# A change to a kernel

A Trainium2 kernel in Tile for eight cores. Each change is traced through the code before it is run; then its result is given, and at the end why.

## The inputs

From the reference program:

~~~python
D_MODEL = 2048
BATCH = 1
SEQ = 256
DEPTH = 2
HEAD_DIM = 64
N_Q_HEADS = 16
N_KV_HEADS = 4
GQA_GROUP = N_Q_HEADS // N_KV_HEADS
ATTN_WIDTH = N_Q_HEADS * HEAD_DIM
KV_WIDTH = N_KV_HEADS * HEAD_DIM
WINDOW = 128
BLOCK = 128
SSM_WIDTH = D_MODEL // 2
SSM_GROUP_CH = 16
SSM_GROUPS = SSM_WIDTH // SSM_GROUP_CH
SSM_STATE = 64
DT_MIN = 1e-3
DT_MAX = 1e-1
D_FF = -(-8 * D_MODEL // (3 * 256)) * 256
OFF_Q = 0
OFF_K = OFF_Q + ATTN_WIDTH
OFF_V = OFF_K + KV_WIDTH
OFF_U = OFF_V + KV_WIDTH
OFF_G = OFF_U + SSM_WIDTH
IN_WIDTH = OFF_G + 2 * D_MODEL
RMS_EPS = 1e-6
kernel_name = "hybrid_swa_sink_s5_gated_block"
~~~

The reference program's inputs, by name, type and shape, before any split over the cores:

~~~text
x: bfloat16 [1, 256, 2048]
norm_mix_g: bfloat16 [2, 2048]
w_in: bfloat16 [2, 2048, 6656]
gate_bias: bfloat16 [2, 4096]
q_norm_g: bfloat16 [2, 64]
k_norm_g: bfloat16 [2, 64]
attn_sinks: bfloat16 [2, 16]
ssm_lambda_re: bfloat16 [2, 64, 64]
ssm_lambda_im: bfloat16 [2, 64, 64]
ssm_log_dt: bfloat16 [2, 64]
ssm_b_re: bfloat16 [2, 64, 64, 16]
ssm_b_im: bfloat16 [2, 64, 64, 16]
ssm_c_re: bfloat16 [2, 64, 16, 64]
ssm_c_im: bfloat16 [2, 64, 16, 64]
ssm_d: bfloat16 [2, 1024]
ssm_glu_w: bfloat16 [2, 1024, 1024]
ssm_glu_b: bfloat16 [2, 1024]
w_attn_branch: bfloat16 [2, 1024, 2048]
w_ssm_branch: bfloat16 [2, 1024, 2048]
w_out: bfloat16 [2, 2048, 2048]
norm_ffn_g: bfloat16 [2, 2048]
w_ffn_in: bfloat16 [2, 2048, 11264]
w_ffn_out: bfloat16 [2, 5632, 2048]
~~~

## The kernel

This version passes the check below. Parts that the changes do not touch are left out, as marked.

~~~python
import contextlib
import math
import numpy as np
import ml_dtypes
import concourse.bass as bass
from concourse import mybir
F32 = mybir.dt.float32
BF = mybir.dt.bfloat16
HF = mybir.dt.float16
I32 = mybir.dt.int32
ALU = mybir.AluOpType
AF = mybir.ActivationFunctionType
AX = mybir.AxisListType
ALL8 = ("core_a", "core_b", "hbm")
GROUPS = [list(range(8))]
EPS = 1e-6
# ... lines 17 to 44 left out
def _consts():
    p = np.arange(128)
    t = np.arange(256)
    tv = np.broadcast_to(np.arange(128, dtype=np.float32), (128, 128))
    tm = np.broadcast_to((np.arange(128) > 0).astype(np.float32), (128, 128))
    rowmask = (p[:, None] // 32 == np.arange(4)[None]).astype(np.float32)
    parity = ((p[:, None] // 16) % 2 == np.arange(2)[None]).astype(np.float32)
    half = (p[:, None] // 64 == np.arange(2)[None]).astype(np.float32)
    dist = (p[:, None] - (t[None] - 128)).astype(np.float32)
# ... lines 54 to 62 left out
def kernel(tc, ins, outs):
    nc = tc.nc
    V, S, G, PE, SY = nc.vector, nc.scalar, nc.gpsimd, nc.tensor, nc.sync
    out = outs[0]
    cf, cb, csl = _consts()
    d_f = nc.inline_tensor(cf, name="c_f32")
    d_b = nc.inline_tensor(cb, name="c_bf16")
    d_sl = nc.inline_tensor(csl, name="c_slopes")
    NF = cf.shape[1]
    es = contextlib.ExitStack()
    with es:
        cpool = es.enter_context(tc.tile_pool(name="const", bufs=1))
        wpool = es.enter_context(tc.tile_pool(name="wts", bufs=1))
        apool = es.enter_context(tc.tile_pool(name="acts", bufs=1))
        ps_mm = es.enter_context(tc.psum_pool(name="psmm", bufs=5))
        ps_sm = es.enter_context(tc.psum_pool(name="pssm", bufs=3))
        pid = SY.partition_id()
        pid_g = G.partition_id()
        def ct(shape, dt, name):
            return cpool.tile(shape, dt, name=name)
        def at(shape, dt, tag, bufs):
            return apool.tile(shape, dt, name=tag, tag=tag, bufs=bufs)
        def mmps():
            return ps_mm.tile([128, 512], F32, name="mm", tag="mm")
        def smps(shape, dt):
# ... lines 88 to 93 stand in the diff
        cbt = ct([128, 640], BF, "cbt")
        SY.dma_start(out=cbt[:], in_=d_b[:, :])
        ident = cbt[:, 0:128]
        ident16 = ct([128, 128], HF, "ident16")
        V.tensor_copy(ident16[:], ident)
        ident32 = ct([128, 128], F32, "ident32")
        V.tensor_copy(ident32[:], ident)
        cmask = cbt[:, 128:640].rearrange("p (j c) -> p j c", j=4)
        W = [dict(), dict()]
        wq = []
        DEPTH_Q = 3
        def wdma(dst, src):
            i = SY.dma_start(out=dst, in_=src)
            if len(wq) >= DEPTH_Q:
                tc.add_manual_dep(i.ins, wq[-DEPTH_Q].ins.name,
                                  mybir.DependencyInfo(mybir.DependencyClass.Sync, mybir.DependencyReason.DATA),
                                  reason="weight queue depth")
            wq.append(i)
        def load_uv(l):
            wi = ins["w_in"][l].rearrange("(k p) c -> p k c", p=128)
            wA = W[l]["A"] = wpool.tile([128, 16, 192], BF, name="wA")
            for ks in (slice(0, 8), slice(8, 16)):
                wdma(wA[:, ks, 0:128], wi[:, ks, bass.ds(pid * 128 + 1536, 128)])
                wdma(wA[:, ks, 128:192], wi[:, ks, bass.ds((pid // 2) * 64 + 1280, 64)])
        def load_qk(l):
            wi = ins["w_in"][l].rearrange("(k p) c -> p k c", p=128)
            wQ = W[l]["Q"] = wpool.tile([128, 16, 192], BF, name="wQ")
            for ks in (slice(0, 8), slice(8, 16)):
                wdma(wQ[:, ks, 0:128], wi[:, ks, bass.ds(pid * 128, 128)])
                wdma(wQ[:, ks, 128:192], wi[:, ks, bass.ds((pid // 2) * 64 + 1024, 64)])
        def load_glu(l):
            gl = W[l]["glu"] = wpool.tile([128, 8, 128], BF, name="wglu")
            wdma(gl[:], ins["ssm_glu_w"][l].rearrange("(k p) c -> p k c", p=128))
        def load_gates(l):
            wi = ins["w_in"][l].rearrange("(k p) c -> p k c", p=128)
            wG = W[l]["G"] = wpool.tile([128, 16, 512], BF, name="wG")
            for ks in (slice(0, 8), slice(8, 16)):
                for a in range(2):
                    wdma(wG[:, ks, a * 256:a * 256 + 256], wi[:, ks, bass.ds(pid * 256 + 2560 + 2048 * a, 256)])
        def load_branch(l):
            for nm, src in (("ab", "w_attn_branch"), ("sb", "w_ssm_branch")):
                t = W[l][nm] = wpool.tile([128, 8, 256], BF, name="w" + nm)
                wdma(t[:], ins[src][l].rearrange("(k p) c -> p k c", p=128))
            t = W[l]["out"] = wpool.tile([128, 16, 256], BF, name="wout")
            for ks in (slice(0, 8), slice(8, 16)):
                wdma(t[:, ks], ins["w_out"][l].rearrange("(k p) c -> p k c", p=128)[:, ks])
        def load_ffn(l):
            wf = ins["w_ffn_in"][l].rearrange("(k p) c -> p k c", p=128)
            ch = W[l]["f"] = []
            for ci, (c0, cw) in enumerate(((0, 256), (256, 256), (512, 192))):
                halves = []
                for q in range(2):
                    t = wpool.tile([128, 8, 2, cw], BF, name=f"wf{ci}{q}")
                    for a in range(2):
                        wdma(t[:, :, a, :], wf[:, 8 * q:8 * q + 8, bass.ds(pid * FF + DFF * a + c0, cw)])
                    halves.append(t)
                ch.append(halves)
            wo = ins["w_ffn_out"][l]
            fo = W[l]["fo"] = []
            for k0, kn in ((0, 2), (2, 2), (4, 1)):
                t = wpool.tile([128, kn, 2048], BF, name=f"wfo{k0}")
                wdma(t[:], wo[128 * k0:128 * (k0 + kn)].rearrange("(k p) c -> p k c", p=128))
                fo += [t[:, i] for i in range(kn)]
# ... lines 157 to 163 stand in the diff
        gnf = ct([128, 2, 2, 2], F32, "gnf")
        V.tensor_copy(gnf[:], gn[:])
        xres = [ct([128, 256], F32, f"xres{h}") for h in range(2)]
        for h in range(2):
            V.tensor_copy(xres[h][:], xb_in[:, h])
        def bcast(stream, dst, src, **kw):
            with tc.collective(replica_groups=GROUPS, shared_outs=[dst], sems=1, stream=stream) as cc:
                inc = cc.remote_dma_broadcast_einops(dst, src, remote_sem=cc.sems[0], **kw)
                cc.wait_inc(cc.sems[0], inc if isinstance(inc, int) else 16, acquire=[dst])
        XG = {}
        XL = {}
        def send_x(h, which, l):
            pay = at([128, 258], HF, f"pay{h}", 1)
            junk = at([128, 256], HF, "junk", 1)
            sp = at([128, 1], F32, "sp", 2)
            S.activation(junk[:], xres[h][:], AF.Square, accum_out=sp[:])
            V.tensor_scalar(sp[:], sp[:], 1.0 / 2048.0, EPS / 8.0, ALU.mult, ALU.add)
            pb = pay[:, 256:258].bitcast(BF)
            V.tensor_copy(pb[:, 0:1], sp[:])
            V.tensor_tensor(pb[:, 1:2], sp[:], pb[:, 0:1], ALU.subtract)
            tp = smps([128, 2, 128], F32)
            for f in range(2):
                PE.transpose(tp[:, f], xres[h][:, 128 * f:128 * f + 128], ident32[:])
# ... lines 187 to 202 stand in the diff
            xm = at([128, n], F32, tag + "_x", 2)
            yi = y[:].bitcast(I32)
            V.tensor_scalar(yi, x[:].bitcast(I32), 1, None, ALU.logical_shift_right)
            V.tensor_scalar(xm[:], x[:], -0.5, None, ALU.mult)
            V.tensor_scalar(yi, yi, -1.0, 1597463007.0, ALU.mult, ALU.add)
            for _ in range(3):
                if n == 1:
                    V.scalar_tensor_tensor(t[:], y[:], xm[:], y[:], ALU.mult, ALU.mult)
                else:
                    V.tensor_tensor(t[:], y[:], y[:], ALU.mult)
                    V.tensor_tensor(t[:], t[:], xm[:], ALU.mult)
                V.scalar_tensor_tensor(y[:], t[:], 1.5, y[:], ALU.add, ALU.mult)
            return y
        def rstd_of(h, tag):
            xg = XG[h]
            ss = at([128, 1], F32, f"ss{h}", 2)
            V.tensor_reduce(ss[:], xg[:, :, 256:258].bitcast(BF), AX.XY, ALU.add)
# ... lines 220 to 251 stand in the diff
        pv = ct([128, 4, 2], BF, "pv")
        G.dma_start(out=pv[:, 0], in_=ins["ssm_d"][:, :].rearrange("l c -> c l"))
        G.dma_start(out=pv[:, 1], in_=ins["ssm_glu_b"][:, :].rearrange("l c -> c l"))
        for g in range(2):
            G.dma_start(out=pv[64 * g:64 * g + 64, 2], in_=ins["q_norm_g"][:, :].rearrange("l d -> d l"))
            G.dma_start(out=pv[64 * g:64 * g + 64, 3], in_=ins["k_norm_g"][:, :].rearrange("l d -> d l"))
        sk = ct([128, 2, 2], BF, "sk")
        G.dma_start(out=sk[:], in_=ins["attn_sinks"][:, :].unsqueeze(0).to_broadcast([128, 2, 2]))
        gbias = ct([128, 2, 2, 256], BF, "gbias")
        for a in range(2):
            G.dma_start(out=gbias[:, :, a, :],
# ... lines 263 to 268 stand in the diff
        lr = lamf[:, 0].rearrange("p l j -> p (l j)")
        li = lamf[:, 1].rearrange("p l j -> p (l j)")
        ld = lamf[:, 2].rearrange("p l j -> p (l j)")
        def pt(name):
            return ct([128, 8], F32, name)
        dtt, mag, f0, sn, sh = pt("dtt"), pt("mag"), pt("f0"), pt("sn"), pt("sh")
        t0, t1, t2, t3, fr, fi = pt("t0"), pt("t1"), pt("t2"), pt("t3"), pt("fr"), pt("fi")
        S.activation(dtt[:], ld, AF.Exp)
        V.tensor_tensor(t0[:], lr, dtt[:], ALU.mult)
        S.activation(mag[:], t0[:], AF.Exp)
        V.tensor_tensor(t1[:], li, dtt[:], ALU.mult)
        V.tensor_scalar(t1[:], t1[:], INV2PI, None, ALU.mult)
        V.tensor_scalar(t2[:], t1[:], MAGIC, MAGIC, ALU.add, ALU.subtract)
        V.tensor_tensor(f0[:], t1[:], t2[:], ALU.subtract)
        S.activation(sn[:], f0[:], AF.Sin, scale=TWO_PI)
        S.activation(sh[:], f0[:], AF.Sin, scale=PI_)
        mc, ms_ = pt("mc"), pt("ms128")
        def frac(dst, tmp, src):
            V.tensor_scalar(tmp, src, MAGIC, MAGIC, ALU.add, ALU.subtract)
            V.tensor_tensor(dst, src, tmp, ALU.subtract)
        def rot128():
            V.tensor_scalar(t1[:], f0[:], 128.0, None, ALU.mult)
            frac(t1[:], t2[:], t1[:])
            S.activation(ms_[:], t1[:], AF.Sin, scale=TWO_PI)
            S.activation(mc[:], t1[:], AF.Sin, scale=PI_)
            V.tensor_tensor(mc[:], mc[:], mc[:], ALU.mult)
            V.tensor_scalar(mc[:], mc[:], -2.0, 1.0, ALU.mult, ALU.add)
            V.tensor_tensor(mc[:], mc[:], mag[:], ALU.mult)
            V.tensor_tensor(ms_[:], ms_[:], mag[:], ALU.mult)
        def tables(l):
            F = at([128, 4, 128], F32, "m1", 1)
            N = at([128, 4, 128], F32, "m2", 1)
            for j in range(4):
                V.tensor_scalar(F[:, j], tv, f0[:, 4 * l + j:4 * l + j + 1], None, ALU.mult)
            frac(F[:], N[:], F[:])
            sinT = ct([128, 4, 128], BF, f"sinT{l}")
            cosT = ct([128, 4, 128], BF, f"cosT{l}")
            S.activation(N[:], F[:], AF.Sin, scale=PI_)
            S.activation(sinT[:], F[:], AF.Sin, scale=TWO_PI)
            S.activation(N[:], N[:], AF.Square)
            V.tensor_scalar(cosT[:], N[:], -2.0, 1.0, ALU.mult, ALU.add)
            P[l]["sin"], P[l]["cos"] = sinT, cosT
        def coeffs():
# ... lines 312 to 328 left out
        pvf = ct([128, 4, 2], F32, "pvf")
        kg8 = ct([128, 2], F32, "kg8")
        nsk = ct([128, 2, 2], F32, "nsk")
        bias = ct([128, 2, 256], F32, "bias")
        hgb = ct([128, 2], F32, "hgb")
        def misc_prep():
            V.tensor_copy(pvf[:], pv[:])
            V.tensor_scalar(kg8[:], pvf[:, 3], 8.0, None, ALU.mult)
            V.tensor_scalar(nsk[:], sk[:], -1.0, None, ALU.mult)
            for h in range(2):
                V.scalar_tensor_tensor(bias[:, h], dist, slope[:, h:h + 1], maskb, ALU.mult, ALU.add)
            V.tensor_scalar(hgb[:], pvf[:, 1], 0.5, None, ALU.mult)
        def layer_prep(l):
# ... lines 342 to 366 left out
            for ri in range(2):
                tp = smps([128, 128], BF)
                PE.transpose(tp[:], bbp[:, ri].rearrange("p j h -> p (j h)"), ident)
                bt = at([128, 4, 128], BF, f"BT{ri}", 1)
                V.tensor_tensor(bt[:], tp[:].unsqueeze(1).to_broadcast([128, 4, 128]),
                                rowmask.unsqueeze(2).to_broadcast([128, 4, 128]), ALU.mult)
                p["BT"].append(bt)
            cts = []
            for ri in range(2):
                cp = at([128, 2, 64], BF, "cp", 2)
                for g in range(2):
                    V.tensor_scalar(cp[:, g], cc_in[:, ri, l], parity[:, g:g + 1], None, ALU.mult)
                tp = smps([128, 128], BF)
                PE.transpose(tp[:], cp[:].rearrange("p g q -> p (g q)"), ident)
                for sgn in ((1.0, -1.0) if ri == 0 else (-1.0,)):
                    c = at([128, 4, 128], BF, f"CT{ri}{int(sgn > 0)}", 1)
                    V.scalar_tensor_tensor(c[:], tp[:].unsqueeze(1).to_broadcast([128, 4, 128]), sgn, cmask,
                                           ALU.mult, ALU.mult)
                    cts.append(c)
            p["Cr"], p["nCr"], p["nCi"] = cts
            dd = at([128, 128], BF, "dd", 1)
            V.tensor_scalar(dd[:], ident, pvf[:, 0, l:l + 1], None, ALU.mult)
            p["D"] = dd
        vpad = [[ct([128, 192], HF, f"vpad{b}_{q}") for b in range(2)] for q in range(2)]
# ... lines 391 to 502 stand in the diff
                for j in range(4):
                    PE.matmul(bp[:, j], p["BT"][ri][:, j], uT[:], start=True, stop=True)
                S.activation(bu[:, ri], bp[:], AF.Copy)
            m1 = at([128, 2, 4, 128], BF, "m1", 1)
            m2 = at([128, 2, 4, 128], BF, "m2", 1)
            for ri in range(2):
                V.tensor_tensor(m1[:, ri], bu[:, ri], p["cos"][:], ALU.mult)
                V.tensor_tensor(m2[:, ri], bu[:, ri], p["sin"][:], ALU.mult)
            bp_ = at([128, 2, 4, 128], BF, "bprime", 1)
            V.tensor_tensor(bp_[:, 0], m1[:, 0], m2[:, 1], ALU.add)
            V.tensor_tensor(bp_[:, 1], m1[:, 1], m2[:, 0], ALU.subtract)
            if h == 1:
                c2 = CARRY[l]
                V.tensor_tensor(bp_[:, :, :, 0], bp_[:, :, :, 0], c2[:], ALU.add)
            w = at([128, 2, 4, 128], BF, "wscan", 1)
# ... lines 518 to 523 stand in the diff
                sl = slice(4 * l, 4 * l + 4)
                V.tensor_tensor(c2[:], w[:, :, :, 127], mc[:, sl].unsqueeze(1).to_broadcast([128, 2, 4]), ALU.mult)
# ... lines 526 to 536 stand in the diff
                for j in range(4):
                    PE.matmul(y[:], cm[:, j], src[:, j], start=False, stop=(cm is p["nCr"] and j == 3))
            q = at([128, 128], F32, "gq", 1)
            S.activation(q[:], y[:], AF.Square)
            V.tensor_scalar(q[:], q[:], 0.044715, 1.0, ALU.mult, ALU.add)
            V.tensor_tensor(q[:], q[:], y[:], ALU.mult)
# ... lines 543 to 648 stand in the diff
                        lhs, rhs = actT5[h][:, n // 2], w5[:, 512 * (n % 2):512 * (n % 2) + 512]
                    PE.matmul(ps[:], lhs, rhs, start=(k == 0), stop=(k == 5))
                dst = src[:, 2 * n:2 * n + 2].rearrange("p s c -> p (s c)")
                if n % 2 == 0:
# ... lines 653 to 696 stand in the diff
~~~

## The check

Each version is built for the chip and then run in the instruction-level simulator with its race detector on. The run must end, and the outputs must be finite and agree with the reference within bounds. A version can fail by a data race, a semaphore race, a deadlock, NaN or inf, wrong values, a read of memory that it has not written, or a refusal by the build. The simulator fills memory that was never written with NaN and refuses most reads of bytes that still belong to an earlier tile. Tile gives a tile its slot at its first write; tiles of one tag take their slots in the order in which the code first writes them, while other ready work may be reordered; a deadlock over slots is found when the kernel is built.

## Change 1, to the kernel above

~~~diff
--- before.py
+++ after.py
@@ -88,6 +88,8 @@
             return ps_sm.tile(shape, dt, name="sm", tag="sm")
         xb_in = at([128, 2, 256], BF, "tg0", 1)
         SY.dma_start(out=xb_in[:], in_=ins["x"][0].rearrange("(h p) c -> p h c", p=128))
+        warm = ct([128, 1], F32, "warm")
+        V.memset(warm[:], 0.0)
         gn = ct([128, 2, 2, 2], BF, "gn")
         SY.dma_start(out=gn[:, 0], in_=ins["norm_mix_g"][:, :].rearrange("l (f p) -> p l f", p=128))
         SY.dma_start(out=gn[:, 1], in_=ins["norm_ffn_g"][:, :].rearrange("l (f p) -> p l f", p=128))
@@ -157,7 +159,24 @@
             fo5 = W[l]["fo5"] = wpool.tile([128, 1024], BF, name="wfo5")
             for a in range(2):
                 wdma(fo5[64 * a:64 * a + 64, :], wo[640:704, 1024 * a:1024 * a + 1024])
+        S.activation(warm[:], warm[:], AF.Square)
         load_uv(0)
+        cfa = at([128, 640], F32, "fsrc", 1)
+        SY.dma_start(out=cfa[:], in_=d_f[:, 0:640])
+        tv, dist, maskb = cfa[:, 0:128], cfa[:, 128:384], cfa[:, 384:640]
+        cft = ct([128, NF - 640], F32, "cft")
+        SY.dma_start(out=cft[:], in_=d_f[:, 640:NF])
+        o = 0
+        tm = cft[:, o:o + 128]; o += 128
+        rowmask = cft[:, o:o + 4]; o += 4
+        parity = cft[:, o:o + 2]; o += 2
+        halfm = cft[:, o:o + 2]; o += 2
+        lam = ct([128, 3, 2, 4], BF, "lam")
+        S.dma_start(out=lam[:, 0], in_=ins["ssm_lambda_re"][:, :, :].rearrange("l (j g) p -> (g p) l j", g=2))
+        S.dma_start(out=lam[:, 1], in_=ins["ssm_lambda_im"][:, :, :].rearrange("l (j g) p -> (g p) l j", g=2))
+        ldt = ins["ssm_log_dt"][:, :].rearrange("l (j g) -> g l j", g=2)
+        for g in range(2):
+            S.dma_start(out=lam[64 * g:64 * g + 64, 2], in_=ldt[g].unsqueeze(0).to_broadcast([64, 2, 4]))
         actT5 = [ct([128, 2, 128], HF, f"actT5_{h}") for h in range(2)]
         for h in range(2):
             G.memset(actT5[h][:], 0.0)
@@ -187,16 +206,20 @@
             V.tensor_scalar(pay[:, 0:128], tp[:, 0], gnf[:, which, l, 0:1], None, ALU.mult)
             S.activation(pay[:, 128:256], tp[:, 1], AF.Copy, scale=gnf[:, which, l, 1:2])
             xg = at([128, 8, 258], HF, f"xg{h}", 1)
-            bcast(f"s{h}", xg[:], pay[:], repeat="R p c -> S p R c")
-            XG[h] = xg
-            if which == 0:
-                lo = at([128, 256], HF, "lo", 1)
+            if which == 1:
+                bcast(f"x{h}", xg[:], pay[:], repeat="R p c -> S p R c")
+            else:
+                lo = at([128, 256], HF, f"lo{h}", 1)
                 for f in range(2):
                     V.scalar_tensor_tensor(lo[:, 128 * f:128 * f + 128], tp[:, f], gnf[:, which, l, f:f + 1],
                                            pay[:, 128 * f:128 * f + 128], ALU.mult, ALU.subtract)
                 xl = at([128, 8, 256], HF, f"big{h}", 1)
-                bcast(f"s{h}", xl[:], lo[:], repeat="R p c -> S p R c")
+                with tc.collective(replica_groups=GROUPS, shared_outs=[xg[:], xl[:]], sems=2, stream=f"x{h}") as cc:
+                    for sem, dst, src in ((cc.sems[0], xg, pay), (cc.sems[1], xl, lo)):
+                        cc.remote_dma_broadcast_einops(dst[:], src[:], remote_sem=sem, repeat="R p c -> S p R c")
+                        cc.wait_inc(sem, 16, acquire=[dst[:]])
                 XL[h] = xl
+            XG[h] = xg
         def rsqrt(x, n, tag):
             y = at([128, n], F32, tag, 2)
             t = at([128, n], F32, tag + "_t", 2)
@@ -220,32 +243,14 @@
             return rsqrt(ss, 1, f"{tag}{h}")
         def xstat(h, k):
             return XG[h][:, k // 2, (k % 2) * 128:(k % 2) * 128 + 128]
+        es.enter_context(tc.manual_schedule(engines={mybir.EngineType.PE}))
         for h in range(2):
             send_x(h, 0, 0)
         load_qk(0)
         load_glu(0)
-        load_gates(0)
-        load_branch(0)
-        load_ffn(0)
-        cfa = at([128, 640], F32, "fsrc", 1)
-        G.dma_start(out=cfa[:], in_=d_f[:, 0:640])
-        tv, dist, maskb = cfa[:, 0:128], cfa[:, 128:384], cfa[:, 384:640]
-        cft = ct([128, NF - 640], F32, "cft")
-        G.dma_start(out=cft[:], in_=d_f[:, 640:NF])
-        o = 0
-        tm = cft[:, o:o + 128]; o += 128
-        rowmask = cft[:, o:o + 4]; o += 4
-        parity = cft[:, o:o + 2]; o += 2
-        halfm = cft[:, o:o + 2]; o += 2
-        lam = ct([128, 3, 2, 4], BF, "lam")
-        G.dma_start(out=lam[:, 0], in_=ins["ssm_lambda_re"][:, :, :].rearrange("l (j g) p -> (g p) l j", g=2))
-        G.dma_start(out=lam[:, 1], in_=ins["ssm_lambda_im"][:, :, :].rearrange("l (j g) p -> (g p) l j", g=2))
-        ldt = ins["ssm_log_dt"][:, :].rearrange("l (j g) -> g l j", g=2)
-        for g in range(2):
-            G.dma_start(out=lam[64 * g:64 * g + 64, 2], in_=ldt[g].unsqueeze(0).to_broadcast([64, 2, 4]))
         bb_in = ct([128, 2, 2, 4, 16], BF, "bb_in")
-        G.dma_start(out=bb_in[:, 0], in_=ins["ssm_b_re"][:, :, :, :].rearrange("l (j g) p h -> (g p) l j h", g=2))
-        G.dma_start(out=bb_in[:, 1], in_=ins["ssm_b_im"][:, :, :, :].rearrange("l (j g) p h -> (g p) l j h", g=2))
+        S.dma_start(out=bb_in[:, 0], in_=ins["ssm_b_re"][:, :, :, :].rearrange("l (j g) p h -> (g p) l j h", g=2))
+        S.dma_start(out=bb_in[:, 1], in_=ins["ssm_b_im"][:, :, :, :].rearrange("l (j g) p h -> (g p) l j h", g=2))
         cc_in = ct([128, 2, 2, 64], BF, "cc_in")
         G.dma_start(out=cc_in[:, 0], in_=ins["ssm_c_re"][:, :, :, :].rearrange("l g h p -> (g h) l p"))
         G.dma_start(out=cc_in[:, 1], in_=ins["ssm_c_im"][:, :, :, :].rearrange("l g h p -> (g h) l p"))
@@ -263,6 +268,9 @@
                         in_=ins["gate_bias"][:, bass.ds(pid_g * 256 + 2048 * a, 256)].unsqueeze(0).to_broadcast([128, 2, 256]))
         slope = ct([128, 2], F32, "slope")
         G.dma_start(out=slope[:], in_=d_sl[bass.ds(pid_g, 1), :].to_broadcast([128, 2]))
+        load_gates(0)
+        load_branch(0)
+        load_ffn(0)
         P = [dict(), dict()]
         lamf = ct([128, 3, 2, 4], F32, "lamf")
         V.tensor_copy(lamf[:], lam[:])
@@ -391,112 +399,79 @@
         for q in range(2):
             for b in range(2):
                 G.memset(vpad[q][b][:, 64:128], 0.0)
-        tables(0)
-        coeffs()
-        rot128()
-        misc_prep()
-        layer_prep(0)
-        tables(1)
         ST = {}
-        def s1(l, h):
+        EV = {}
+        LOCK = set()
+        def drive(tasks):
+            t = 0.0
+            dve = 0.0
+            live = []
+            for prio, g in tasks:
+                live.append(dict(g=g, prio=prio, ready=0.0, y=next(g)))
+            while live:
+                best = None
+                for a in live:
+                    y = a["y"]
+                    if any(e not in EV for e in y.get("need", ())):
+                        continue
+                    if y.get("lock") in LOCK:
+                        continue
+                    r = max([a["ready"]] + [EV[e] for e in y.get("need", ())])
+                    if y.get("now"):
+                        key = (-1, 0, a["prio"])
+                    elif r <= t:
+                        key = (0, 0, a["prio"])
+                    else:
+                        key = (1, r, a["prio"])
+                    if best is None or key < best[0]:
+                        best = (key, a, r)
+                assert best is not None, [a["y"] for a in live]
+                _, a, r = best
+                lk = a["y"].get("lock")
+                if lk:
+                    LOCK.add(lk)
+                now = a["y"].get("now")
+                try:
+                    y = next(a["g"])
+                except StopIteration:
+                    live.remove(a)
+                    continue
+                if not now:
+                    t = max(t, r) + y.get("c", 0.0)
+                if y.get("dve"):
+                    dve = max(dve, t + y.get("pre", 0.0)) + y["dve"]
+                    a["ready"] = dve + y.get("lat", 0.0)
+                else:
+                    a["ready"] = t + y.get("lat", 0.0)
+                for e, lat in y.get("set", {}).items():
+                    EV[e] = (a["ready"] if y.get("dve") else t) + lat
+                for u in y.get("unlock", ()):
+                    LOCK.discard(u)
+                a["y"] = y
+        def xk(x, k):
+            return x[:, k // 2, (k % 2) * 128:(k % 2) * 128 + 128]
+        def t_ssm(l, h):
+            yield dict(need=[("X", l, h)])
             st = ST[l, h] = {}
-            r = st["r"] = rstd_of(h, "rm")
+            p = P[l]
+            xg = st["xg"] = XG[h]
+            st["xl"] = XL[h]
             w = W[l]["A"]
             ps = mmps()
             for k in range(16):
-                PE.matmul(ps[:, 0:192], xstat(h, k), w[:, k, 0:192], start=(k == 0), stop=(k == 15))
+                PE.matmul(ps[:, 0:192], xk(xg, k), w[:, k], start=(k == 0), stop=(k == 15))
+            r = st["r"] = rstd_of(h, "rm")
             u = at([128, 128], HF, f"u{h}", 1)
             V.tensor_scalar(u[:], ps[:, 0:128], r[:], None, ALU.mult)
             vp = vpad[l][h]
             S.activation(vp[:].rearrange("p (a d) -> p a d", d=64)[:, 0::2, :],
                          ps[:, 128:192].unsqueeze(1).to_broadcast([128, 2, 64]), AF.Copy, scale=r[:])
-            st["xg"] = XG[h]
-            st["u"] = u
-        def s1q(l, h):
-            st = ST[l, h]
-            w = W[l]["Q"]
-            ps = mmps()
-            for k in range(16):
-                PE.matmul(ps[:, 0:192], xstat(h, k), w[:, k], start=(k == 0), stop=False)
-            xl = XL[h]
-            for k in range(16):
-                PE.matmul(ps[:, 0:192], xl[:, k // 2, (k % 2) * 128:(k % 2) * 128 + 128], w[:, k],
-                          start=False, stop=(k == 15))
-            qk = at([128, 3, 64], F32, f"qk{h}", 1)
-            S.activation(qk[:].rearrange("p a d -> p (a d)"), ps[:, 0:192], AF.Copy, scale=st["r"][:])
-            st["qk"] = qk
-        KP = {}
-        def attn(l, h):
-            st = ST[l, h]
-            qk = st["qk"]
-            nb = h + 1
-            sq = at([128, 3, 64], F32, "sq", 1)
-            V.tensor_tensor(sq[:], qk[:], qk[:], ALU.mult)
-            ss = at([128, 3], F32, "ssq", 2)
-            V.tensor_reduce(ss[:], sq[:], AX.X, ALU.add)
-            V.tensor_scalar(ss[:], ss[:], 64.0 * EPS, None, ALU.add)
-            ss = rsqrt(ss, 3, "rq")
-            qn = at([128, 3, 2, 64], F32, "qn", 1)
-            for i in range(3):
-                V.tensor_scalar(qn[:, i], qk[:, i].unsqueeze(1).to_broadcast([128, 2, 64]), ss[:, i:i + 1], None, ALU.mult)
-            tp = smps([128, 3, 128], F32)
-            for i in range(3):
-                PE.transpose(tp[:, i], qn[:, i].rearrange("p a d -> p (a d)"), ident32[:])
-            qT = at([128, 2, 128], HF, "qT", 1)
-            S.activation(qT[:], tp[:, 0:2], AF.Copy, scale=pvf[:, 2, l:l + 1])
-            V.scalar_tensor_tensor(qT[64:128], tp[64:128, 0:2], pvf[64:128, 2, l:l + 1], qT[64:128], ALU.mult, ALU.subtract)
-            if h == 0:
-                KP[l] = at([128, 2, 256], HF, "kpad", 1)
-            kp = KP[l]
-            bl = slice(128 * h, 128 * h + 128)
-            S.activation(kp[:, 0, bl], tp[:, 2], AF.Copy, scale=kg8[:, l:l + 1])
-            V.scalar_tensor_tensor(kp[:, 1, bl], tp[:, 2], kg8[:, l:l + 1], kp[:, 0, bl], ALU.mult, ALU.subtract)
-            nk = 128 * nb
-            sc = smps([128, 2, nk], F32)
-            for hd in range(2):
-                for i in range(2):
-                    PE.matmul(sc[:, hd], qT[:, hd], kp[:, i, 0:nk], start=(i == 0), stop=(i == 1))
-            s = at([128, 2, nk], F32, "s", 1)
-            V.tensor_tensor(s[:], sc[:], bias[:, :, 256 - nk:256], ALU.add)
-            nm = at([128, 2], F32, "nm", 2)
-            V.tensor_reduce(nm[:], s[:], AX.X, ALU.max, negate=True)
-            V.tensor_tensor(nm[:], nm[:], nsk[:, l], ALU.min)
-            p = at([128, 2, nk], HF, "p", 1)
-            sm = at([128, 2], F32, "sm_", 2)
-            e = at([128, 2], F32, "es", 2)
-            V.tensor_tensor(e[:], nm[:], nsk[:, l], ALU.subtract)
-            S.activation(e[:], e[:], AF.Exp)
-            for hd in range(2):
-                S.activation(p[:, hd], s[:, hd], AF.Exp, bias=nm[:, hd:hd + 1], accum_out=sm[:, hd:hd + 1])
-            V.tensor_tensor(sm[:], sm[:], e[:], ALU.add)
-            V.reciprocal(sm[:], sm[:])
-            for hd in range(2):
-                V.tensor_scalar(p[:, hd], p[:, hd], sm[:, hd:hd + 1], None, ALU.mult)
-            pp = smps([128, 2 * nb, 128], HF)
-            for hd in range(2):
-                for b in range(nb):
-                    PE.transpose(pp[:, hd * nb + b], p[:, hd, 128 * b:128 * b + 128], ident16[:])
-            pT = at([128, 2 * nb, 128], HF, "pT", 1)
-            V.tensor_copy(pT[:], pp[:])
-            yps = smps([128, 128], F32)
-            n = 0
-            for hd in range(2):
-                for b in range(nb):
-                    PE.matmul(yps[:], vpad[l][b][:, 64 * hd:64 * hd + 128], pT[:, hd * nb + b],
-                              start=(n == 0), stop=(n == 2 * nb - 1))
-                    n += 1
-            ya = at([128, 128], HF, f"ya{h}", 1)
-            S.activation(ya[:], yps[:], AF.Copy)
-            yg = at([128, 8, 128], HF, f"yag{h}", 1)
-            bcast(f"a{h}", yg[:], ya[:], repeat="R p c -> S p R c")
-            st["yag"] = yg
-        CARRY = {}
-        def ssm(l, h):
-            st, p = ST[l, h], P[l]
+            yield dict(c=1.6, lat=0.7, set={("S1", l, h): 0.0})
             tp = smps([128, 128], HF)
-            PE.transpose(tp[:], st["u"][:], ident16[:])
+            PE.transpose(tp[:], u[:], ident16[:])
             uT = at([128, 128], HF, f"uT{h}", 1)
             V.tensor_copy(uT[:], tp[:])
+            yield dict(c=0.1, lat=0.4, need=[("PREP", l)] + ([("C2", l)] if h else []), lock="ssm")
             bu = at([128, 2, 4, 128], BF, "bu", 1)
             for ri in range(2):
                 bp = smps([128, 4, 128], F32)
@@ -518,6 +493,12 @@
             for ri in range(2):
                 V.tensor_tensor_scan(w[:, ri].rearrange("p j t -> p (j t)"), p["d0"][:].rearrange("p j t -> p (j t)"),
                                      bp_[:, ri].rearrange("p j t -> p (j t)"), 0.0, ALU.mult, ALU.add)
+            pc = at([128, 2, 4, 128], BF, "m1", 1)
+            pz = at([128, 2, 4, 128], BF, "m2", 1)
+            for ri in range(2):
+                V.tensor_tensor(pc[:, ri], w[:, ri], p["cos"][:], ALU.mult)
+                V.tensor_tensor(pz[:, ri], w[:, ri], p["sin"][:], ALU.mult)
+            sets = {}
             if h == 0:
                 c2 = CARRY[l] = at([128, 2, 4], F32, "c2", 1)
                 ca = at([128, 2, 4], F32, "ca", 1)
@@ -526,11 +507,8 @@
                 V.tensor_tensor(ca[:], w[:, :, :, 127], ms_[:, sl].unsqueeze(1).to_broadcast([128, 2, 4]), ALU.mult)
                 V.tensor_tensor(c2[:, 0], c2[:, 0], ca[:, 1], ALU.subtract)
                 V.tensor_tensor(c2[:, 1], c2[:, 1], ca[:, 0], ALU.add)
-            pc = at([128, 2, 4, 128], BF, "m1", 1)
-            pz = at([128, 2, 4, 128], BF, "m2", 1)
-            for ri in range(2):
-                V.tensor_tensor(pc[:, ri], w[:, ri], p["cos"][:], ALU.mult)
-                V.tensor_tensor(pz[:, ri], w[:, ri], p["sin"][:], ALU.mult)
+                sets = {("C2", l): 0.0}
+            yield dict(c=0.85, pre=0.5, dve=6.5, lat=0.1, set=sets)
             y = smps([128, 128], F32)
             PE.matmul(y[:], p["D"][:], uT[:], start=True, stop=False)
             for src, cm in ((pc[:, 0], p["Cr"]), (pz[:, 0], p["nCi"]), (pc[:, 1], p["nCi"]), (pz[:, 1], p["nCr"])):
@@ -543,106 +521,210 @@
             S.activation(q[:], q[:], AF.Tanh, scale=math.sqrt(2.0 / math.pi))
             g2 = at([128, 128], HF, f"g2{h}", 1)
             V.scalar_tensor_tensor(g2[:], q[:], 1.0, y[:], ALU.add, ALU.mult)
-            gg = at([128, 8, 128], HF, f"big{h}", 1)
-            bcast(f"s{h}", gg[:], g2[:], repeat="R p c -> S p R c")
+            gg = at([128, 8, 128], HF, f"gg{h}", 1)
+            bcast(f"g{h}", gg[:], g2[:], repeat="R p c -> S p R c")
+            yield dict(c=1.3, lat=4.5, unlock=["ssm"])
             z = smps([128, 128], F32)
             for k in range(8):
                 PE.matmul(z[:], W[l]["glu"][:, k], gg[:, k], start=(k == 0), stop=(k == 7))
-            th = at([128, 128], F32, "gth", 1)
+            th = at([128, 128], F32, "gq", 1)
             S.activation(th[:], z[:], AF.Tanh, bias=hgb[:, l:l + 1], scale=0.25)
             y2 = at([128, 128], HF, f"y2{h}", 1)
             V.scalar_tensor_tensor(y2[:], th[:], 1.0, g2[:], ALU.add, ALU.mult)
             yg = at([128, 8, 128], HF, f"ysg{h}", 1)
-            bcast(f"s{h}", yg[:], y2[:], repeat="R p c -> S p R c")
+            bcast(f"y{h}", yg[:], y2[:], repeat="R p c -> S p R c")
             st["ysg"] = yg
-        def s2(l, h):
+            yield dict(c=0.55, set={("Y", l, h): 3.8, ("GLU", l, h): 0.0})
+        KP = {}
+        CARRY = {}
+        def t_attn(l, h):
+            yield dict(need=[("S1", l, h)])
+            st = ST[l, h]
+            w = W[l]["Q"]
+            ps = mmps()
+            for k in range(16):
+                PE.matmul(ps[:, 0:192], xk(st["xg"], k), w[:, k], start=(k == 0), stop=False)
+            yield dict(c=1.6, need=[("XL", l, h)])
+            for k in range(16):
+                PE.matmul(ps[:, 0:192], xk(st["xl"], k), w[:, k], start=False, stop=(k == 15))
+            qk = at([128, 3, 64], F32, f"qk{h}", 1)
+            S.activation(qk[:].rearrange("p a d -> p (a d)"), ps[:, 0:192], AF.Copy, scale=st["r"][:])
+            yield dict(c=1.6, need=["MISC"] + ([("AT", l, 0)] if h else []), lock="attn", set={("QK", l, h): 0.0}, lat=0.4)
+            nb = h + 1
+            sq = at([128, 3, 64], F32, "qn", 1)
+            V.tensor_tensor(sq[:], qk[:], qk[:], ALU.mult)
+            ss = at([128, 3], F32, "ssq", 2)
+            V.tensor_reduce(ss[:], sq[:], AX.X, ALU.add)
+            V.tensor_scalar(ss[:], ss[:], 64.0 * EPS, None, ALU.add)
+            ss = rsqrt(ss, 3, "rq")
+            qn = at([128, 3, 2, 64], F32, "qn", 1)
+            for i in range(3):
+                V.tensor_scalar(qn[:, i], qk[:, i].unsqueeze(1).to_broadcast([128, 2, 64]), ss[:, i:i + 1], None, ALU.mult)
+            yield dict(dve=2.4, lat=0.1)
+            tp = smps([128, 3, 128], F32)
+            for i in range(3):
+                PE.transpose(tp[:, i], qn[:, i].rearrange("p a d -> p (a d)"), ident32[:])
+            qT = at([128, 2, 128], HF, "qT", 1)
+            S.activation(qT[:], tp[:, 0:2], AF.Copy, scale=pvf[:, 2, l:l + 1])
+            V.scalar_tensor_tensor(qT[64:128], tp[64:128, 0:2], pvf[64:128, 2, l:l + 1], qT[64:128], ALU.mult, ALU.subtract)
+            if h == 0:
+                KP[l] = at([128, 2, 256], HF, "kpad", 1)
+            kp = KP[l]
+            bl = slice(128 * h, 128 * h + 128)
+            S.activation(kp[:, 0, bl], tp[:, 2], AF.Copy, scale=kg8[:, l:l + 1])
+            V.scalar_tensor_tensor(kp[:, 1, bl], tp[:, 2], kg8[:, l:l + 1], kp[:, 0, bl], ALU.mult, ALU.subtract)
+            yield dict(c=0.4, dve=0.8, pre=0.3, lat=0.3)
+            nk = 128 * nb
+            sc = smps([128, 2, nk], F32)
+            for hd in range(2):
+                for i in range(2):
+                    PE.matmul(sc[:, hd], qT[:, hd], kp[:, i, 0:nk], start=(i == 0), stop=(i == 1))
+            sx = at([128, 2, nk], F32, "s", 1)
+            V.tensor_tensor(sx[:], sc[:], bias[:, :, 256 - nk:256], ALU.add)
+            nm = at([128, 2], F32, "nm", 2)
+            V.tensor_reduce(nm[:], sx[:], AX.X, ALU.max, negate=True)
+            V.tensor_tensor(nm[:], nm[:], nsk[:, l], ALU.min)
+            p = at([128, 2, nk], HF, "p", 1)
+            sm = at([128, 2], F32, "sm_", 2)
+            e = at([128, 2], F32, "es", 2)
+            V.tensor_tensor(e[:], nm[:], nsk[:, l], ALU.subtract)
+            for hd in range(2):
+                S.activation(p[:, hd], sx[:, hd], AF.Exp, bias=nm[:, hd:hd + 1], accum_out=sm[:, hd:hd + 1])
+            S.activation(e[:], e[:], AF.Exp)
+            V.tensor_tensor(sm[:], sm[:], e[:], ALU.add)
+            V.reciprocal(sm[:], sm[:])
+            for hd in range(2):
+                V.tensor_scalar(p[:, hd], p[:, hd], sm[:, hd:hd + 1], None, ALU.mult)
+            yield dict(c=0.3 * nb, dve=1.2, lat=2.0)
+            pp = smps([128, 2 * nb, 128], HF)
+            for hd in range(2):
+                for b in range(nb):
+                    PE.transpose(pp[:, hd * nb + b], p[:, hd, 128 * b:128 * b + 128], ident16[:])
+            pT = at([128, 2 * nb, 128], HF, "pT", 1)
+            V.tensor_copy(pT[:], pp[:])
+            yield dict(c=0.15 * nb, lat=0.4)
+            yps = smps([128, 128], F32)
+            n = 0
+            for hd in range(2):
+                for b in range(nb):
+                    PE.matmul(yps[:], vpad[l][b][:, 64 * hd:64 * hd + 128], pT[:, hd * nb + b],
+                              start=(n == 0), stop=(n == 2 * nb - 1))
+                    n += 1
+            ya = at([128, 128], HF, f"ya{h}", 1)
+            S.activation(ya[:], yps[:], AF.Copy)
+            yg = at([128, 8, 128], HF, f"yag{h}", 1)
+            bcast(f"a{h}", yg[:], ya[:], repeat="R p c -> S p R c")
+            st["yag"] = yg
+            yield dict(c=0.2, set={("YA", l, h): 3.6, ("AT", l, h): 0.0}, unlock=["attn"])
+        def t_gate(l, h):
+            yield dict(need=[("S1", l, h)])
             st = ST[l, h]
             ps = mmps()
             w = W[l]["G"]
-            xg = st["xg"]
             for k in range(16):
-                PE.matmul(ps[:], xg[:, k // 2, (k % 2) * 128:(k % 2) * 128 + 128], w[:, k], start=(k == 0), stop=(k == 15))
-            gz = at([128, 512], F32, "gz", 1)
-            V.scalar_tensor_tensor(gz[:], ps[:], st["r"][:], gbias[:, l].rearrange("p a c -> p (a c)"), ALU.mult, ALU.add)
+                PE.matmul(ps[:], xk(st["xg"], k), w[:, k], start=(k == 0), stop=(k == 15))
+                if k % 4 == 3 and k < 15:
+                    yield dict(c=1.05)
+            V.scalar_tensor_tensor(ps[:], ps[:], st["r"][:], gbias[:, l].rearrange("p a c -> p (a c)"), ALU.mult, ALU.add)
             tg = at([128, 512], HF, f"tg{h}", 1)
-            S.activation(tg[:], gz[:], AF.Tanh, scale=0.5)
+            S.activation(tg[:], ps[:], AF.Tanh, scale=0.5)
             st["tg"] = tg
-        def s4(l, h):
+            yield dict(c=1.05, set={("TG", l, h): 0.0})
+        def t_merge(l, h):
+            yield dict(need=[("YA", l, h), ("TG", l, h)])
             st = ST[l, h]
             ps = mmps()
-            for i, (nm, g) in enumerate((("ab", "yag"), ("sb", "ysg"))):
-                for k in range(8):
-                    PE.matmul(ps[:, 256 * i:256 * i + 256], st[g][:, k], W[l][nm][:, k], start=(k == 0), stop=(k == 7))
+            for k in range(8):
+                PE.matmul(ps[:, 0:256], st["yag"][:, k], W[l]["ab"][:, k], start=(k == 0), stop=(k == 7))
             tg = st["tg"]
-            ma = at([128, 256], F32, "ma", 1)
+            ma = at([128, 256], HF, f"ma{h}", 1)
             V.scalar_tensor_tensor(ma[:], tg[:, 0:256], 1.0, ps[:, 0:256], ALU.add, ALU.mult)
+            yield dict(c=1.05, need=[("Y", l, h)])
+            ps = mmps()
+            for k in range(8):
+                PE.matmul(ps[:, 0:256], st["ysg"][:, k], W[l]["sb"][:, k], start=(k == 0), stop=(k == 7))
             ms = at([128, 256], F32, "ms", 1)
-            V.scalar_tensor_tensor(ms[:], tg[:, 256:512], 1.0, ps[:, 256:512], ALU.add, ALU.mult)
-            mg = at([128, 256], HF, "mg", 1)
+            V.scalar_tensor_tensor(ms[:], tg[:, 256:512], 1.0, ps[:, 0:256], ALU.add, ALU.mult)
+            mg = at([128, 256], HF, f"mg{h}", 1)
             V.scalar_tensor_tensor(mg[:], ms[:], 0.25, ma[:], ALU.mult, ALU.add)
+            yield dict(c=1.05, lat=1.1)
             tp = smps([128, 2, 128], HF)
             for f in range(2):
                 PE.transpose(tp[:, f], mg[:, 128 * f:128 * f + 128], ident16[:])
             mT = at([128, 2, 128], HF, f"mT{h}", 1)
             S.activation(mT[:], tp[:], AF.Copy, scale=0.5)
             mgg = at([128, 8, 256], HF, f"big{h}", 1)
-            bcast(f"s{h}", mgg[:], mT[:].rearrange("p f t -> p (f t)"), repeat="R p c -> S p R c")
-            st["mgg"] = mgg
-        def s5(l, h):
-            st = ST[l, h]
+            bcast(f"m{h}", mgg[:], mT[:].rearrange("p f t -> p (f t)"), repeat="R p c -> S p R c")
+            yield dict(c=0.15, lat=4.5, set={("S4", l, h): 0.0})
             ps = mmps()
             for k in range(16):
-                PE.matmul(ps[:, 0:256], st["mgg"][:, k // 2, (k % 2) * 128:(k % 2) * 128 + 128], W[l]["out"][:, k],
-                          start=(k == 0), stop=(k == 15))
+                PE.matmul(ps[:, 0:256], xk(mgg, k), W[l]["out"][:, k], start=(k == 0), stop=(k == 15))
+                if k == 7:
+                    yield dict(c=1.05)
             V.tensor_tensor(xres[h][:], xres[h][:], ps[:, 0:256], ALU.add)
+            yield dict(c=1.05, lat=0.7, set={("S5", l, h): 0.0})
             send_x(h, 1, l)
+            yield dict(c=0.45, set={("X2", l, h): 5.0})
         CH = (256, 256, 192)
-        def s6(l, h):
-            st = ST[l, h]
+        def t_ffn(l, h):
+            yield dict(need=[("X2", l, h)])
+            xg = XG[h]
             r = rstd_of(h, "rf")
             hr = at([128, 1], F32, "hr", 2)
             V.tensor_scalar(hr[:], r[:], 0.5, None, ALU.mult)
             r2 = at([128, 1], F32, "r2", 2)
             V.tensor_tensor(r2[:], r[:], hr[:], ALU.mult)
-            xg = XG[h]
             actT = []
+            def turn(ci, ac):
+                tp = smps([128, 2, 128], HF)
+                PE.transpose(tp[:, 0], ac[:, 0:128], ident16[:])
+                PE.transpose(tp[:, 1], ac[:, 128:256], ident16[:])
+                if ci < 2:
+                    a = at([128, 2, 128], HF, f"aT{h}", 2)
+                    S.activation(a[:], tp[:], AF.Copy)
+                    actT.extend([a[:, 0], a[:, 1]])
+                else:
+                    a = at([128, 128], HF, f"aT4{h}", 1)
+                    S.activation(a[:], tp[:, 0], AF.Copy)
+                    for q in range(2):
+                        V.tensor_copy(actT5[h][64 * q:64 * q + 64, q], tp[64 * q:64 * q + 64, 1])
+                    actT.append(a[:])
+            prev = None
             for ci, cw in enumerate(CH):
                 ps = mmps()
                 pv_ = ps[:].rearrange("p (a c) -> p a c", a=2)
                 w = W[l]["f"][ci]
                 for k in range(16):
-                    PE.matmul(pv_[:, :, 0:cw], xg[:, k // 2, (k % 2) * 128:(k % 2) * 128 + 128], w[k // 8][:, k % 8],
-                              start=(k == 0), stop=(k == 15))
-                th = at([128, 256], HF, "fth", 2)
+                    PE.matmul(pv_[:, :, 0:cw], xk(xg, k), w[k // 8][:, k % 8], start=(k == 0), stop=(k == 15))
+                    if k % 4 == 3:
+                        if prev is not None and k == 11:
+                            turn(*prev)
+                            prev = None
+                        if k < 15:
+                            yield dict(c=2 * cw * 4 / 1950.0)
+                th = at([128, 256], HF, f"fth{h}", 1)
                 S.activation(th[:, 0:cw], pv_[:, 0, 0:cw], AF.Tanh, scale=hr[:])
-                tt = at([128, 256], HF, "ftt", 2)
+                tt = at([128, 256], HF, f"ftt{h}", 1)
                 V.scalar_tensor_tensor(tt[:, 0:cw], th[:, 0:cw], 1.0, pv_[:, 0, 0:cw], ALU.add, ALU.mult)
-                ac = at([128, 256], HF, "fac", 2)
+                ac = at([128, 256], HF, f"fac{h}", 1)
                 V.scalar_tensor_tensor(ac[:, 0:cw], pv_[:, 1, 0:cw], r2[:], tt[:, 0:cw], ALU.mult, ALU.mult)
-                tp = smps([128, 2, 128], HF)
-                PE.transpose(tp[:, 0], ac[:, 0:128], ident16[:])
-                if ci < 2:
-                    PE.transpose(tp[:, 1], ac[:, 128:256], ident16[:])
-                    a = at([128, 2, 128], HF, f"aT{h}", 2)
-                    S.activation(a[:], tp[:], AF.Copy)
-                    actT += [a[:, 0], a[:, 1]]
-                else:
+                if ci == 2:
                     V.tensor_copy(ac[:, 192:256], ac[:, 128:192])
-                    PE.transpose(tp[:, 1], ac[:, 128:256], ident16[:])
-                    a = at([128, 128], HF, f"aT4{h}", 1)
-                    S.activation(a[:], tp[:, 0], AF.Copy)
-                    for q in range(2):
-                        S.activation(actT5[h][64 * q:64 * q + 64, q], tp[64 * q:64 * q + 64, 1], AF.Copy)
-                    actT += [a[:]]
-            st["actT"] = actT
-        def s7(l, h):
-            st = ST[l, h]
-            actT = st["actT"]
+                prev = (ci, ac)
+                yield dict(c=2 * cw * 4 / 1950.0, lock="s7" if ci == 2 else None,
+                           set={("S6", l, h): 0.0} if ci == 2 else {})
             w, w5 = W[l]["fo"], W[l]["fo5"]
             src = at([128, 8, 256], HF, "fsrc", 1)
+            pss = [mmps(), mmps()]
+            for n in range(2):
+                for k in range(4):
+                    PE.matmul(pss[n][:], actT[k], w[k][:, 512 * n:512 * n + 512], start=(k == 0), stop=False)
+            yield dict(c=2.1)
+            turn(*prev)
+            yield dict(c=0.1, lat=0.7)
             for n in range(4):
-                ps = mmps()
-                for k in range(6):
+                ps = pss[n] if n < 2 else mmps()
+                for k in range(4 if n < 2 else 0, 6):
                     if k < 5:
                         lhs, rhs = actT[k], w[k][:, 512 * n:512 * n + 512]
                     else:
@@ -653,44 +735,49 @@
                     S.activation(dst, ps[:], AF.Copy)
                 else:
                     V.tensor_copy(dst, ps[:])
+                if n < 3:
+                    yield dict(c=0.52 if n < 2 else 1.57)
             rc = at([128, 8, 256], HF, f"big{h}", 1)
-            bcast(f"s{h}", rc[:], src[:], rearrange="R p S c -> S p R c")
+            bcast(f"f{h}", rc[:], src[:], rearrange="R p S c -> S p R c")
             V.tensor_tensor(rc[:, 0:4], rc[:, 0:4], rc[:, 4:8], ALU.add)
             V.tensor_tensor(rc[:, 0:2], rc[:, 0:2], rc[:, 2:4], ALU.add)
-            a3 = at([128, 256], F32, "fs3", 1)
+            a3 = at([128, 256], F32, "ms", 1)
             V.tensor_tensor(a3[:], rc[:, 0], rc[:, 1], ALU.add)
             if l == 0:
                 V.tensor_tensor(xres[h][:], xres[h][:], a3[:], ALU.add)
+                yield dict(c=1.57, lat=6.5, unlock=["s7"], set={("S7", l, h): 0.0})
                 send_x(h, 0, 1)
+                yield dict(c=0.45, set={("X", 1, h): 4.5, ("XL", 1, h): 6.0})
             else:
-                xo = at([128, 256], BF, f"xo{h}", 1)
+                xo = at([128, 256], BF, f"lo{h}", 1)
                 V.tensor_tensor(xo[:], xres[h][:], a3[:], ALU.add)
                 xf = at([128, 8, 256], BF, f"big{h}", 1)
-                bcast(f"s{h}", xf[:], xo[:], repeat="R p c -> S p R c")
+                bcast(f"o{h}", xf[:], xo[:], repeat="R p c -> S p R c")
                 SY.dma_start(out=out[0, 128 * h:128 * h + 128, :], in_=xf[:].rearrange("p r c -> p (r c)"))
-        def mix(l, h):
-            s1(l, h)
-            s1q(l, h)
-            ssm(l, h)
-            attn(l, h)
-            s2(l, h)
-            s4(l, h)
-            s5(l, h)
-        def ffn(l, h):
-            s6(l, h)
-            s7(l, h)
-        mix(0, 0)
-        mix(0, 1)
-        layer_prep(1)
-        load_uv(1)
-        load_qk(1)
-        load_glu(1)
-        load_gates(1)
-        load_branch(1)
-        ffn(0, 0)
-        mix(1, 0)
-        ffn(0, 1)
-        load_ffn(1)
-        mix(1, 1)
-        ffn(1, 0)
-        ffn(1, 1)
+                yield dict(c=1.57, unlock=["s7"])
+        def t_load():
+            for need, f in ((("S1", 0, 1), load_uv), (("QK", 0, 1), load_qk), (("GLU", 0, 1), load_glu),
+                            (("TG", 0, 1), load_gates), (("S5", 0, 1), load_branch), (("S7", 0, 1), load_ffn)):
+                yield dict(need=[need], now=True)
+                f(1)
+        def t_prep():
+            yield dict(now=True)
+            tables(0)
+            coeffs()
+            yield dict(lat=14.0)
+            misc_prep()
+            layer_prep(0)
+            rot128()
+            yield dict(c=0.4, lat=0.0, set={("PREP", 0): 3.0, "MISC": 3.0}, need=[("GLU", 0, 0)])
+            tables(1)
+            yield dict(need=[("GLU", 0, 1), ("S4", 0, 0)], lat=3.0)
+            layer_prep(1)
+            yield dict(c=0.4, set={("PREP", 1): 3.0})
+        EV.update({("X", 0, 0): 10.0, ("X", 0, 1): 12.0, ("XL", 0, 0): 15.0, ("XL", 0, 1): 17.0})
+        tasks = [(0, t_load()), (5, t_prep())]
+        for l in range(2):
+            for h in range(2):
+                b = 100 * l + 10 * h
+                tasks += [(b + 1, t_ssm(l, h)), (b + 2, t_attn(l, h)), (b + 0, t_merge(l, h)),
+                          (b + 300, t_gate(l, h)), (b + 120, t_ffn(l, h))]
+        drive(tasks)
~~~

### Trace

1. Hunks in the diff's order.
   - `warm` constant with memset, then a Square on it.
   - `cfa`, `cft`, `lam` loads move ahead, from the G queue to SY and S.
   - `send_x`: `which == 0` uses one collective with two semaphores for `xg` and `xl`; `lo` becomes `lo{h}`; streams are renamed.
   - `manual_schedule` on PE is entered; `bb_in` goes to S; gate, branch and ffn loads move down.
   - The stage functions become generators run by `drive`.
   - Tags: `gg{h}` new; `gq` takes `gth`; `qn` takes `sq`; `ms` takes `fs3`; `lo{h}` takes `xo`; `gz` becomes an in-place PSUM write; `ma{h}`, `mg{h}`, `fth{h}`, `ftt{h}`, `fac{h}` become per half.
   - The ffn transposes move into `turn`; two output PSUM tiles are opened early.

2. `warm`: `V.memset(warm[:], 0.0)` precedes `S.activation(warm[:], warm[:], AF.Square)` on the same tile, so Tile orders them and the read is of written bytes.

3. Moved loads: `tv`, `dist`, `maskb` are read in `tables` and `misc_prep`; `lamf` copies `lam` later. Every writer precedes its reader under the same name. `S.dma_start` is a legal queue, since the Trainium skill (DMA page) gives plain DMAs to SP or ACT. `cfa` has tag `fsrc`, one slot, shared with the ffn `src`. Could `src` take it before `tables(1)` reads `tv`? Tile's release depends on all accessors, and `tables(1)` needs only ("GLU",0,0), long before ffn(0,0). Closed.

4. `send_x`: semaphore 0 serves `xg`, semaphore 1 serves `xl`, each with one broadcast and `cc.wait_inc(sem, 16, acquire=[dst[:]])`. Can one wait be met by the other's increments? They have separate semaphores. `bcast` waits on `inc` if that is an int and otherwise 16; the new lines always use 16. What the builder returns is not printed, so this stays a small doubt. `XG[h] = xg` is set in both branches.

5. PE order is now code order, so a slot that a PE instruction needs must never wait for a PE instruction later in code. PSUM tag `mm` has 5 slots. Which tiles stay open across a yield? `t_attn` (waiting for XL), `t_gate` (every 4 k), the out matmul of `t_merge`, `t_ffn` (one, or two in `pss`).
   - First trips: X(0,0) is at 10 and X(0,1) at 12, XL at 15 and 17. attn(0,0), attn(0,1) and a gate open their tiles one after another, and `t_ssm` uses one more briefly. Gate(0,1) at priority 310 does not start before gate(0,0) at 300 ends, because gates yield with no latency.
   - Middle: attn(1,0) needs X(1,0), set after ffn(0,0) ends. Then attn(1,0) 1, gate(1,0) 1, ffn(0,1) `pss` 2: at most four. Merge(0,1) is done, because ffn(0,1) needs its X2.
   - Last: ffn(1,1) holds 2, and at n = 2 both early tiles have been copied out.
   The count stays at 5 or less on this walk.

6. Tag `sm` has 3 slots. Is any such tile read after a yield? `tp`, `bp`, `y`, `z`, `sc`, `pp`, `yps` and those of `turn` are each evacuated before the next yield. None is held.

7. SBUF tags held across yields. `pc` and `pz` (`m1`, `m2`) wait for the y matmuls. `tables(1)` may be written in between with `F` in `m1`: `F` then waits for those matmuls. Do the matmuls wait for `F`? They need `pc`, `pz`, `uT`, `p["D"]` and C tiles, not `F`, and non-PE work may be reordered. No cycle. `F` is 4·128·4 = 2048 bytes, as is 2·4·128·2.

8. `gq`: `q` of half 1 may be allocated between `q` and `th` of half 0. `th(0)` then waits for `g2(1)`, which needs y matmuls earlier in code than `z(0)`. No cycle. `c2` for half 1 needs ("C2", l); the `ssm` lock orders `bu`, `bprime`, `wscan`.

9. `kpad`: attn(0,1) needs ("AT",0,0), and attn(1,0) comes after ffn(0,0), so KP[1] follows KP[0]'s last reader. `qn`: the `sq` tile is read by the reduce before the second `qn` is written. Closed by that line order.

10. `xg{h}`: does the X2 broadcast overwrite data that a gate still reads? `t_merge` needs ("TG", l, h), so the gate's matmuls precede it in code. `st["xg"]` is captured at the start of `t_ssm`, and `t_ffn` captures its own. `big{h}` goes `xl`, `mgg`, `rc`, and then `xl` or `xf`; merge needs YA, after the `xl` matmuls. The streams differ, but each collective names the buffer in `shared_outs`, so tile tracking still applies locally.

11. `t_ffn`: `turn(0)` runs at k = 11 of chunk 1, `turn(1)` at k = 11 of chunk 2, so `actT` has 4 entries when `pss` uses k = 0..3. `turn(2)` adds entry 4 and fills `actT5` before k = 4 and 5. `fac{h}` with one slot: the next `ac` waits for transposes already earlier on PE. Before `turn(2)`, columns 192:256 are copied, so rows 64:128 are written. Start at k = 0 and stop at k = 5 hold per tile; the early group stays open in its own bank, so another group's first matmul does not clear its bits (the Trainium skill, PSUM page, gives the bank as the zero region).

12. Operands: `V.scalar_tensor_tensor(ps[:], ps[:], st["r"][:], gbias...)` has one PSUM tensor input and an fp32 PSUM output, which that page allows. `V.tensor_copy(actT5...)` reads PSUM on VectorE. Both legal.

13. `drive` and weights: does every layer 1 consumer find `W[1]`? `t_load` is chosen at once when its need is set: uv after S1(0,1), qk after QK(0,1), gates after TG(0,1), ffn after S7(0,1). Gate(1,0) at 400 runs after gate(0,1) at 310; ffn(1,0) needs TG(1,0), which yields to ffn(0,1) at 130. PREP(1) needs S4(0,0) and GLU(0,1), so the single-slot `BT` and `CT` tiles have lost their layer 0 readers.

14. Space: added `gg` 4096 and `mg` 512 bytes; gone `gz` 2048, `fs3` 1024, `sq` 768, `gth` 512, and 512 from `lo`/`xo`. No growth.

15. Forecast: no fault follows from the printed lines. The riskiest new access is the `mm` slot use under fixed PE order, closed by the count of at most five in step 5; the literal 16 and the added streams remain as doubts. A pass is expected.

Verdict before the run: it passes the check (chance of passing: 71 in 100).

### Result

The version passed the check.

## Why change 1 passed

A near version read memory that it had not written, or went out of bounds:

~~~text
concourse.bass_interp.WorkerFailure: Worker process crashed during simulation: 1 (exit code 1), 2 (exit code 1), 4 (exit code 1), 5 (exit code 1), 7 (exit code 1), 8 (exit code 1)
Worker 1 raised RuntimeError: Attempt to read data for sbuf tensor pvf_291 (id: 69) accessed memory that's uninitialized
(The other workers' errors are in this exception's `raised`, and on stderr.)
~~~

From that version to this one:

~~~diff
--- before.py
+++ after.py
@@ -766,9 +766,8 @@
             coeffs()
             yield dict(lat=14.0)
+            misc_prep()
             layer_prep(0)
-            yield dict(c=0.4, lat=0.0, set={("PREP", 0): 3.0})
             rot128()
-            misc_prep()
-            yield dict(set={"MISC": 3.0}, need=[("GLU", 0, 0)])
+            yield dict(c=0.4, lat=0.0, set={("PREP", 0): 3.0, "MISC": 3.0}, need=[("GLU", 0, 0)])
             tables(1)
             yield dict(need=[("GLU", 0, 1), ("S4", 0, 0)], lat=3.0)
~~~

The easiest place to break was the order in which `t_prep` writes the small constants against the code that reads them. `layer_prep(0)` holds `V.tensor_scalar(dd[:], ident, pvf[:, 0, l:l + 1], None, ALU.mult)`, and `pvf` is written only by `V.tensor_copy(pvf[:], pv[:])` inside `misc_prep()`. Tile derives a dependency from accesses in code order, so a read traced before its write gets no wait on it.

The near version called `layer_prep(0)` first and `misc_prep()` after `rot128()`. Its message, "sbuf tensor pvf_291 (id: 69) accessed memory that's uninitialized", names that tensor; the `dd` line is likely the reader, since the message gives no instruction.

Here `misc_prep()` stands directly before `layer_prep(0)`. The other readers are held by `drive`: `t_attn` yields `need=["MISC"]` before it uses `pvf`, `kg8`, `nsk` and `bias`, and `t_ssm` needs `("PREP", l)` before the `hgb` read. Both events are set by the yield after `misc_prep()`, `layer_prep(0)` and `rot128()`. In the old kernel the straight calls `misc_prep()` then `layer_prep(0)` gave the same order. The rule comes from the code and the message.

On a chip. No chip run of this version is shown, and a pass in the simulator leaves that open.

The trace in hindsight. The forecast was right, but no step tested the place that broke in the near version: `misc_prep()` before `layer_prep(0)`, with the reads of `pvf` and `hgb`. Step 13 looked at PREP only for layer 1. Step 3 says "Every writer precedes its reader under the same name" of the moved loads alone. Step 9 does not follow where it says "attn(1,0) comes after ffn(0,0), so KP[1] follows KP[0]'s last reader": that reader is in attn(0,1), which ffn(0,0) does not need, and only the order in which `drive` picks the two, at priorities 12 and 102 under the `attn` lock, puts attn(0,1) first. The count of at most five `mm` tiles in step 5 followed a hand walk with guessed timings; the pass settles that no slot deadlock arises, and the doubt over the literal 16 closes.

To carry over. When straight-line setup calls become scheduled generator steps, check that each helper filling a constant is traced before every helper reading it, and that each event a reader needs is set after that helper.
